# A change to a kernel

A Trainium2 kernel in raw Bass for eight cores. Each change is traced through the code before it is run; then its result is given, and at the end why.

## The inputs

From the reference program:

~~~python
D_MODEL = 1024
BATCH = 4
SEQ = 4096
DEPTH = 4
DEC_BATCH = 8
DEC_SEQ = 32
PAST_LEN = 1024
CHUNK = 64
N_MIXERS = 2
N_SGU_LAYERS = (DEPTH + 1) // 2
N_CONV_LAYERS = DEPTH // 2
SGU_CHUNK = 128
SGU_HEADS = 4
D_SGU_FFN = 6 * D_MODEL
D_SGU = D_SGU_FFN // 2
SGU_HEAD_DIM = D_SGU // SGU_HEADS
CONV_WIDTH = 31
CONV_STATE = CONV_WIDTH - 1
D_FF = -(-8 * D_MODEL // (3 * 256)) * 256
RMS_EPS = 1e-6
LN_EPS = 1e-5
kernel_name = "streaming_gmlp_conformer_conv_hybrid"
def setup_inputs(seed: int = 0) -> dict:
    key = jax.random.key(seed)
    ks = jax.random.split(key, 32)
    f32 = jnp.float32
    def nrm(k, shape, scale):
        return jax.random.normal(k, shape, f32) * scale
    def gain(k, shape):
        return 1.0 + 0.02 * jax.random.normal(k, shape, f32)
    return {
        "x_prompt": nrm(ks[0], (BATCH, SEQ, D_MODEL), 1.0),
        "x_sample": nrm(ks[1], (DEC_BATCH, DEC_SEQ, D_MODEL), 1.0),
        "state_conv": nrm(ks[2], (N_CONV_LAYERS, DEC_BATCH, CONV_STATE, D_MODEL), 0.5),
        "norm_mix_g": gain(ks[3], (DEPTH, D_MODEL)),
        "norm_ffn_g": gain(ks[4], (DEPTH, D_MODEL)),
        "norm_final_g": gain(ks[5], (D_MODEL,)),
        "sgu_w_in": nrm(ks[6], (N_SGU_LAYERS, D_MODEL, D_SGU_FFN), D_MODEL ** -0.5),
        "sgu_b_in": nrm(ks[7], (N_SGU_LAYERS, D_SGU_FFN), 0.02),
        "sgu_ln_g": gain(ks[8], (N_SGU_LAYERS, D_SGU)),
        "sgu_ln_b": nrm(ks[9], (N_SGU_LAYERS, D_SGU), 0.02),
        "sgu_w_s": nrm(ks[10], (N_SGU_LAYERS, SGU_HEADS, SGU_CHUNK, SGU_CHUNK), 0.5 * SGU_CHUNK ** -0.5),
        "sgu_b_s": gain(ks[11], (N_SGU_LAYERS, SGU_HEADS, SGU_CHUNK)),
        "sgu_w_out": nrm(ks[12], (N_SGU_LAYERS, D_SGU, D_MODEL), D_SGU ** -0.5),
        "sgu_b_out": nrm(ks[13], (N_SGU_LAYERS, D_MODEL), 0.02),
        "conv_w_pw1": nrm(ks[14], (N_CONV_LAYERS, D_MODEL, 2 * D_MODEL), D_MODEL ** -0.5),
        "conv_b_pw1": nrm(ks[15], (N_CONV_LAYERS, 2 * D_MODEL), 0.02),
        "conv_w_dw": nrm(ks[16], (N_CONV_LAYERS, CONV_WIDTH, D_MODEL), CONV_WIDTH ** -0.5),
        "conv_b_dw": nrm(ks[17], (N_CONV_LAYERS, D_MODEL), 0.02),
        "conv_ln_g": gain(ks[18], (N_CONV_LAYERS, D_MODEL)),
        "conv_ln_b": nrm(ks[19], (N_CONV_LAYERS, D_MODEL), 0.02),
        "conv_w_pw2": nrm(ks[20], (N_CONV_LAYERS, D_MODEL, D_MODEL), D_MODEL ** -0.5),
        "conv_b_pw2": nrm(ks[21], (N_CONV_LAYERS, D_MODEL), 0.02),
        "ffn_w_gate": nrm(ks[22], (DEPTH, D_MODEL, D_FF), D_MODEL ** -0.5),
        "ffn_w_up": nrm(ks[23], (DEPTH, D_MODEL, D_FF), D_MODEL ** -0.5),
        "ffn_w_down": nrm(ks[24], (DEPTH, D_FF, D_MODEL), D_FF ** -0.5),
    }
~~~

## The kernel

This version passes the check below. Parts that the changes do not touch are left out, as marked.

~~~python
import numpy as np
from contextlib import ExitStack
import concourse.bass as bass
import concourse.mybir as mybir
from concourse.bass_utils import run_bass_kernel_spmd
F32 = mybir.dt.float32
BF16 = mybir.dt.bfloat16
AF = mybir.ActivationFunctionType
ALU = mybir.AluOpType
NCORES = 8
D = 1024
KC = 8
DEPTH = 4
DSGU = 3072
DFF = 2816
ST_COLS = [(0, 1152), (1152, 1088)]
T_ALL = 2240
MAIN1 = 1024
# ... lines 19 to 25 stand in the diff
SLOT = 4096
NSLOT = 3
NUG = 8
PP_LAYOUT = {}
_off = 0
for _name, _n in [("mixg", 32), ("ffng", 32), ("fing", 8), ("binu", 48), ("lng", 48), ("lnb", 48),
                  ("bout", 16), ("bpw1", 32), ("bdwq", 64), ("clng", 16), ("clnb", 16),
# ... lines 33 to 37 left out
    def then_inc(self, sem, n):
        return self
# ... lines 40 to 59 left out
    def wait_ge(self, sem, value):
        if self.raw is not None and self.seen.get(sem.name, 0) < value:
            self.seen[sem.name] = value
            self.raw.wait_ge(sem, value)
# ... lines 64 to 69 left out
    def tick(self, key):
        self.n += self.step
        self.value[key] = self.n
        return self.sem, self.step
    def at(self, key):
        return self.sem, self.value.get(key, 0)
    def last(self):
        return self.sem, self.n
def build_program():
    nc = bass.Bass("TRN2", target_bir_lowering=False)
    def din(name, shape):
        return nc.dram_tensor(name, list(shape), F32, kind="ExternalInput").ap()
    def dout(name, shape):
        return nc.dram_tensor(name, list(shape), F32, kind="ExternalOutput").ap()
# ... lines 84 to 105 left out
    d_in = nc.dram_tensor("glu_by_phase", [KC, 128, 4, max(NT)], BF16, kind="Internal").ap()
    d_out = nc.dram_tensor("conv_by_phase", [KC, 4, 128, max(NO)], F32, kind="Internal").ap()
    with ExitStack() as es:
# ... lines 109 to 112 left out
        BIG = sb("BIG", [128, 30720], BF16)
        AUX = sb("AUX", [128, 15872], BF16)
        RING = sb("RING", [128, NSLOT, SLOT], BF16)
        SQ = sb("SQ", [128, 2, KC, 384], BF16)
        FT = sb("FT", [128, 6, 384], F32)
# ... lines 118 to 126 left out
        TAIL = sb("TAIL", [128, 2, KC * 4, 8], BF16)
        STATS = sb("STATS", [128, 10, 6, 6], F32)
        MV = sb("MV", [128, 10, 2], F32)
        SC = sb("SC", [128, 4, 10], F32)
        EPS = sb("EPS", [128, 2], F32)
        FLAG = sb("FLAG", [128, 1], F32)
        ps = es.enter_context(nc.psum_tensor("ps", [128, 8, 512], F32))
        VS = SQ[:].rearrange("p a k n -> p (a k n)")[:, 0:2 * DSGU].bitcast(F32)
        VN = BIG[:, 0:10 * DSGU].rearrange("p (c n) -> p c n", n=DSGU)
# ... lines 136 to 141 stand in the diff
        SQL = SQ[:].rearrange("p a k n -> p (a k n)")[:, 0:5 * 1120].rearrange("p (c n) -> p c n", n=1120)
        YS = [AUX[:, 0:6144].bitcast(F32).rearrange("p (c n) -> p c n", n=384),
              AUX[:, 6144:12288].bitcast(F32).rearrange("p (c n) -> p c n", n=384),
              BIG[:, 0:6144].bitcast(F32).rearrange("p (c n) -> p c n", n=384)]
        UG = AUX[:, 0:NUG * 1152].rearrange("p (c n) -> p c n", n=1152)
        BV = AUX[:, 9216:9216 + 2 * DSGU].bitcast(F32)
        CB = BV.rearrange("p (c n) -> p c n", n=128)
# ... lines 149 to 157 stand in the diff
        def squares_of(kc):
            return SQL[:, kc] if kc < 5 else SQE[:, kc - 5]
        def pcol(name, idx):
            o = PP_LAYOUT[name] + idx
            return PPS[:, o:o + 1]
        def count(name, step=1):
            return Count(nc, es, name, step)
        c_mm = count("mm_done")
        c_sq = count("squares")
# ... lines 167 to 173 left out
        c_tail = count("tail_copied")
        c_cc = count("conv_evicted")
        c_lna = count("ln_scalars_act")
# ... lines 177 to 181 left out
        c_glu = count("glu")
# ... lines 183 to 188 left out
        c_vs = count("v_sample")
        c_cb = count("mix_bias")
        c_mixf = count("mix_affine")
        c_gated = count("u_gated")
        c_padz = count("pad_zeroed")
        c_flag = count("glu_flagged")
        c_cs = count("conv_bf16")
# ... lines 196 to 201 stand in the diff
        d_y = {(tt, kc): count("d_y%d_%d" % (tt, kc), 16) for tt in range(3) for kc in range(KC)}
        d_ring = [count("d_ring%d" % i, 16) for i in range(NSLOT)]
# ... lines 204 to 210 stand in the diff
        d_bv = [count("d_bv%d" % i, 16) for i in range(6)]
        d_gb = [count("d_gb0", 16), count("d_gb1", 16)]
        d_v = count("d_vout", 16)
# ... lines 214 to 220 stand in the diff
        load_no = {}
        load_parts = {}
        last_group = {}
        def bank(key):
            return group_no[key] % 8
        def tiles_of(st):
            T = ST_COLS[st][1]
# ... lines 228 to 274 left out
        def conv_cols(st, tt):
            first = ([0, 64, 160], [0, 96, 192])[st]
            return first[tt], (first + [NO[st]])[tt + 1] - first[tt]
        def out_parts(st, tt, c0, n):
            nm = whole(st, tt, n)
            parts = [(c0, nm, conv_cols(st, tt)[0])]
# ... lines 281 to 283 left out
        LN_MEAN, LN_RSTD = (0, 1, 4), (2, 3, 5)
# ... lines 285 to 292 left out
        def wait_bank(e, key):
            g = len(group_no)
            group_no[key] = g
            if g - 8 in freed_by:
                e.wait_ge(*freed_by[g - 8])
            return g % 8
# ... lines 299 to 307 left out
        def pe_stats(e, st, site, tiles, tt):
            c0, n = tiles[tt]
            key = ("norm", st, site, tt)
            b = wait_bank(e, key)
            for kc in range(KC):
                e.wait_ge(*c_sq.at((st, site, tt, kc)))
                mm = e.matmul(ps[:, b, 0:n], lhsT=ONES[:, :], rhs=SQ[:, tt % 2, kc, 0:n],
                              start=(kc == 0), stop=(kc == KC - 1))
            mm.then_inc(*c_mm.tick(key))
        def ring_view(s, off, kc, n):
            return RING[:, s or 0, off:off + kc * n].rearrange("p (k n) -> p k n", n=n)
        def pe_sgu(e, st, layer, t_v, tiles):
# ... lines 320 to 322 left out
            for nb in range(6):
                for i, (ci, cc0, rows, tt) in enumerate(chunks):
                    if nb == 0 and i == 2:
                        pe_stats(e, st, site, t_v, 2)
# ... lines 327 to 334 left out
                    mm.then_inc(*c_mm.tick(key))
                    if nb == 1 and i == 0:
                        pe_rowsum(e, st, l)
            for what, idx in SGU_ORDER:
# ... lines 339 to 342 left out
                else:
                    for m, tt in wo_order(idx):
                        if idx == 3 and tt > 0 and m == 3:
                            pe_stats(e, st, ("f", layer), tiles, tt - 1)
                        pe_wo(e, st, l, idx, tiles, m, tt)
        def pe_rowsum(e, st, l):
# ... lines 349 to 354 left out
            mm.then_inc(*c_mm.tick(key))
        def pe_u(e, st, l, dc, tiles):
            for tt, (c0, n) in enumerate(tiles):
# ... lines 358 to 365 left out
                mm.then_inc(*c_mm.tick(key))
        def pe_mix(e, st, l, dc, tiles, chunks):
            hd = dc // 6
            for tt, (c0, n) in enumerate(tiles):
# ... lines 370 to 375 left out
                mm.then_inc(*c_mm.tick(key))
        def pe_wo(e, st, l, hd, tiles, m, tt):
# ... lines 378 to 383 left out
            for kc in range(6):
                dc = hd * 6 + kc
                e.wait_ge(*c_gated.at((st, l, dc, tt)))
                mm = e.matmul(ps[:, b, 0:n], lhsT=w[:, kc, off:off + 128], rhs=UG[:, dc % NUG, c0:c0 + n],
                              start=(kc == 0), stop=(kc == 5))
            mm.then_inc(*c_mm.tick(key))
        def pe_conv(e, st, layer, tiles_c1, tiles):
            l = layer // 2
            site = ("m", layer)
            for m2 in range(4):
                for tt, (c0, n) in enumerate(tiles_c1):
                    for j in range(2):
                        m = m2 * 2 + j
                        if m == 1 and tt == 0:
                            pe_stats(e, st, site, tiles_c1, 2)
                        for half in range(2):
# ... lines 400 to 407 left out
                            mm.then_inc(*c_mm.tick(key))
            for gi in range(32):
                kc, g = gi // 4, gi % 4
                key = ("conv", st, l, gi)
                b = wait_bank(e, key)
                e.wait_ge(*d_xi[kc % 2].at((st, l, kc)))
# ... lines 414 to 436 stand in the diff
            w = ring_view(s, 0, 8, 512)
            off = (m % 4) * 128
            e.wait_ge(*c_hc.at((st, l, kc, tt)))
            mm = e.matmul(ps[:, b, 0:n], lhsT=w[:, kc, off:off + 128], rhs=hA[:, kc, c0:c0 + n],
                          start=(kc == 0), stop=(kc == KC - 1))
            if kc == KC - 1:
                mm.then_inc(*c_mm.tick(key))
        def pe_ln(e, st, l, tt, q, kc, b):
            t0, k = conv_cols(st, tt)
            if q == 0:
                e.wait_ge(*c_cs.at((st, l, kc)))
                src = CB16[st][:, kc]
            else:
                e.wait_ge(*c_sq.at((st, ("ln", l), kc)))
                src = squares_of(kc)[:, 0:4 * NO[st]]
            mm = e.matmul(ps[:, b, 0:4 * k].rearrange("p (q n) -> p q n", q=4), lhsT=ONES[:, :],
                          rhs=src.rearrange("p (q n) -> p q n", q=4)[:, :, t0:t0 + k],
                          start=(kc == 0), stop=(kc == KC - 1))
            if kc == KC - 1:
                mm.then_inc(*c_mm.tick(("ln", st, l, tt, q)))
        def pe_ffn(e, st, layer, tiles):
            site = ("f", layer)
            for mb in range(11):
                for tt, (c0, n) in enumerate(tiles):
                    for j in range(2):
                        if mb == 0 and tt == 0 and j == 1:
                            pe_stats(e, st, site, tiles, 2)
                        for half in range(2):
                            key = ("gu", st, layer, mb * 2 + j, tt, half)
                            b = wait_bank(e, key)
                            s = wait_weights(e, ("wgu", st, layer, mb), key)
# ... lines 468 to 472 left out
                            mm.then_inc(*c_mm.tick(key))
            for m, tt in DOWN_ORDER:
                if m == KC - 1 and tt > 0:
                    pe_stats(e, st, next_site(("f", layer)), tiles, tt - 1)
# ... lines 477 to 481 left out
                for kc in range(22):
                    e.wait_ge(*c_glu.at(("a", st, layer, kc, tt)))
                    mm = e.matmul(ps[:, b, 0:n], lhsT=w[:, kc, :], rhs=A_[:, kc, c0:c0 + n],
                                  start=(kc == 0), stop=(kc == 21))
                mm.then_inc(*c_mm.tick(key))
        def prog_pe(e):
            e.wait_ge(*c_cst.at("ones"))
            for st in range(NST):
                plan, t_final = tiles_of(st)
                pe_stats(e, st, ("m", 0), plan[0][0], 0)
                pe_stats(e, st, ("m", 0), plan[0][0], 1)
# ... lines 493 to 499 left out
                pe_stats(e, st, ("z", DEPTH), t_final, 2)
        def act_square(e, st, site, tiles, tt, kc):
            c0, n = tiles[tt]
            if tt == 2:
                e.wait_ge(*c_mm.at(("norm", st, site, 0)))
            wait_x(e, st, site, kc, tt)
            e.activation(out=SQ[:, tt % 2, kc, 0:n], in_=xA[:, kc, c0:c0 + n],
                         func=AF.Square).then_inc(*c_sq.tick((st, site, tt, kc)))
        def act_rstd(e, st, site, tiles, tt):
            c0, n = tiles[tt]
            key = ("norm", st, site, tt)
            e.wait_ge(*c_mm.at(key))
# ... lines 512 to 514 left out
            e.activation(out=FT[:, tt % 2, 0:n], in_=ps[:, bank(key), 0:n], func=AF.Ln, scale=1.0 / D,
# ... lines 516 to 518 left out
            e.activation(out=FT[:, 2 + tt % 2, 0:n], in_=FT[:, tt % 2, 0:n], func=AF.Exp,
                         scale=-0.5).then_inc(*c_rstd.tick((st, site, tt)))
        def act_norm_by_tile(e, st, site, tiles, first=0, end=3):
# ... lines 522 to 528 left out
        def act_sgu(e, st, layer, t_v, tiles):
# ... lines 530 to 534 left out
            for nb in range(6):
                for i, (ci, cc0, rows, tt) in enumerate(chunks):
# ... lines 537 to 544 left out
                    if nb == 1 and i == 0:
                        rs = ("rs", st, l)
                        e.wait_ge(*c_mm.at(rs))
                        e.wait_ge(*c_wsm.at((st, l, 3)))
                        e.activation(out=RSB, in_=ps[:, bank(rs), :], func=AF.Copy).then_inc(*c_rs.tick(rs))
# ... lines 550 to 557 left out
            for dc in range(24):
                for tt, (c0, n) in enumerate(tiles):
                    key = ("u", st, l, dc, tt)
                    e.wait_ge(*c_mm.at(key))
                    if dc < NUG:
                        e.wait_ge(*c_vg.at(("v", st, l, 5, chunks[-1][0])))
                    else:
                        e.wait_ge(*c_mm.at(("wo", st, l, (dc - NUG) // 6, KC - 1, tt)))
                    e.activation(out=UG[:, dc % NUG, c0:c0 + n], in_=ps[:, bank(key), 0:n], func=AF.Gelu_apprx_tanh,
                                 bias=pcol("binu", l * 24 + dc)).then_inc(*c_ug.tick(key))
                    free_bank(key, c_ug.at(key))
            if st == 1:
                e.wait_ge(*d_v.at(l))
            act_norm_by_tile(e, st, ("f", layer), tiles)
        def act_conv(e, st, layer, tiles_c1, tiles):
# ... lines 573 to 579 stand in the diff
                             func=AF.Copy).then_inc(*c_past.tick(("sample", st, l)))
            for m2 in range(4):
                for tt, (c0, n) in enumerate(tiles_c1):
                    for j in range(2):
                        m = m2 * 2 + j
                        key = ("pw1", st, l, m, tt, 1)
                        e.wait_ge(*c_mm.at(key))
                        e.wait_ge(*c_glu.at(c_gate.n - 1))
# ... lines 588 to 603 stand in the diff
                if gi % 4 == 2 and gi >= 6:
                    act_conv_square(e, st, l, gi // 4 - 1)
            e.activation(out=SC[:, 1, 0:1], in_=EPS[:, 1:2], func=AF.Ln)
            act_conv_square(e, st, l, KC - 1)
            act_ln_mean(e, st, l, 0)
            act_ln_mean(e, st, l, 1)
            act_ln_rstd(e, st, l, 0)
            act_ln_mean(e, st, l, 2)
            act_ln_rstd(e, st, l, 1)
            act_ln_rstd(e, st, l, 2)
            act_silu(e, st, l, tiles, 0)
# ... lines 615 to 618 left out
        def wait_conv_out(e, st, l, kc):
            e.wait_ge(*d_co[kc % 2].at((st, l, kc)))
        def act_conv_square(e, st, l, kc):
            wait_conv_out(e, st, l, kc)
            e.activation(out=squares_of(kc)[:, 0:4 * NO[st]], in_=CC[st][:, kc, :],
                         func=AF.Square).then_inc(*c_sq.tick((st, ("ln", l), kc)))
        def act_ln_mean(e, st, l, tt):
            t0, k = conv_cols(st, tt)
            n = 4 * k
            key = ("ln", st, l, tt, 0)
            mean, rstd = FT[:, LN_MEAN[tt], 0:n], FT[:, LN_RSTD[tt], 0:n]
            e.wait_ge(*c_mm.at(key))
            e.activation(out=mean, in_=ps[:, bank(key), 0:n], func=AF.Copy,
                         scale=1.0 / D).then_inc(*c_lna.tick((st, l, tt, "mean")))
            e.activation(out=rstd, in_=ps[:, bank(key), 0:n], func=AF.Square,
                         scale=1.0 / D).then_inc(*c_lna.tick((st, l, tt, "mean2")))
            free_bank(key, c_lna.at((st, l, tt, "mean2")))
        def act_ln_rstd(e, st, l, tt):
            t0, k = conv_cols(st, tt)
            rstd = FT[:, LN_RSTD[tt], 0:4 * k]
            e.wait_ge(*c_lnd.at((st, l, tt, "var")))
            e.activation(out=rstd, in_=rstd, func=AF.Ln, bias=EPS[:, 1:2]).then_inc(
                *c_lna.tick((st, l, tt, "log")))
            e.wait_ge(*c_lna.at((st, l, tt, "log")))
            e.activation(out=rstd, in_=rstd, func=AF.Exp, scale=-0.5).then_inc(
                *c_lna.tick((st, l, tt, "rstd")))
        def act_silu(e, st, l, tiles, tt):
            c0, n = tiles[tt]
            for kc in range(KC):
                e.wait_ge(*c_lnm.at((st, l, tt, kc)))
                for col, w, t0 in out_parts(st, tt, c0, n):
                    h = e.activation(out=hA[:, kc, col:col + w].rearrange("p (t q) -> p q t", q=4),
                                     in_=CC[st][:, kc, :].rearrange("p (q n) -> p q n", q=4)[:, :, t0:t0 + w // 4],
                                     func=AF.Silu, scale=pcol("clng", l * 8 + kc), bias=pcol("clnb", l * 8 + kc))
                h.then_inc(*c_hc.tick((st, l, kc, tt)))
        def act_ffn(e, st, layer, tiles):
            for mb in range(11):
                for tt, (c0, n) in enumerate(tiles):
                    for j in range(2):
                        key = ("gu", st, layer, mb * 2 + j, tt, 0)
                        e.wait_ge(*c_mm.at(key))
                        e.wait_ge(*c_glu.at(c_gate.n - 1))
                        e.activation(out=FT[:, 4 + c_gate.n % 2, 0:n], in_=ps[:, bank(key), 0:n],
# ... lines 662 to 699 left out
        def dve_h(e, st, site, tiles, tt, kcs):
            kind, layer = site
            c0, n = tiles[tt]
            e.wait_ge(*c_rstd.at((st, site, tt)))
            if kind == "z" and st == 1:
                e.wait_ge(*d_cst[0].at(1))
                e.wait_ge(*d_cst[1].at(1))
            for kc in kcs:
                wait_x(e, st, site, kc, tt)
                e.scalar_tensor_tensor(
                    out=YS[tt][:, kc, 0:n] if kind == "z" else hA[:, kc, c0:c0 + n], in0=xA[:, kc, c0:c0 + n],
                    scalar=pcol(GAIN[kind], (layer % DEPTH) * KC + kc), in1=FT[:, 2 + tt % 2, 0:n],
                    op0=ALU.mult, op1=ALU.mult).then_inc(*c_h.tick((st, site, tt, kc)))
        def dve_sgu_first(e, st, l):
            e.wait_ge(*d_ws.at((st, l)))
            e.wait_ge(*d_const[1].at("mask"))
            if (st, l) != (0, 0):
                e.wait_ge(*c_mm.at(("mix", st if l else 0, 1 - l, 23, 2)))
# ... lines 718 to 720 left out
        def dve_sgu(e, st, layer, t_v, tiles):
# ... lines 722 to 727 left out
            for g, (nb, i, ci, cc0, rows, tt) in enumerate(groups):
# ... lines 729 to 731 left out
                e.wait_ge(*c_mm.at(key))
                e.wait_ge(*d_bv[nb].at((st, l)))
# ... lines 734 to 757 left out
            for hd in range(4):
                for mc in range(6):
                    dc = hd * 6 + mc
                    for tt, (c0, n) in enumerate(tiles):
                        key = ("mix", st, l, dc, tt)
                        par = c_mixf.n % 2
                        e.wait_ge(*c_mm.at(key))
                        e.wait_ge(*c_cb.at((st, l, dc)))
                        if c_gated.n >= 2:
                            e.wait_ge(c_gated.sem, c_gated.n - 1)
                        parts = mix_parts(st, c0, n)
                        for w in (32, 128):
                            at = [p[0] for p in parts if p[4] == w]
                            if at:
                                i0 = parts[0][3] if w == 32 else 0
                                a, k = at[0], len(at)
                                mf = e.scalar_tensor_tensor(
                                    out=FT[:, 4 + par, a:a + k * w].rearrange("p (a i) -> p a i", i=w),
# ... lines 776 to 783 left out
                        e.tensor_tensor(out=UG[:, dc % NUG, c0:c0 + n], in0=FT[:, 4 + par, 0:n],
                                        in1=UG[:, dc % NUG, c0:c0 + n],
                                        op=ALU.mult).then_inc(*c_gated.tick((st, l, dc, tt)))
# ... lines 787 to 790 left out
                for m, tt in wo_order(hd):
                    if hd == 3 and tt > 0 and 3 <= m < 7:
                        dve_h(e, st, ("f", layer), tiles, tt - 1, (2 * m - 6, 2 * m - 5))
                    dve_wo(e, st, layer, tiles, hd, m, tt)
            dve_h(e, st, ("f", layer), tiles, 2, range(KC))
# ... lines 796 to 807 left out
        def dve_cb(e, st, l, hd):
            e.wait_ge(*c_vb.at(("v", st, l, 2 if hd < 2 else 5, 9 if st == 1 else 8)))
            e.wait_ge(*c_rs.at(("rs", st, l)))
            e.wait_ge(*d_bs.at((st, l)))
# ... lines 812 to 815 left out
        def dve_wo(e, st, layer, tiles, hd, m, tt):
# ... lines 817 to 819 left out
            e.wait_ge(*c_mm.at(key))
# ... lines 821 to 840 left out
        def dve_conv(e, st, layer, tiles_c1, tiles):
            l = layer // 2
            glu0 = c_glu.n
            e.wait_ge(*c_mm.at(("dn", st, layer - 1, KC - 1, 2)))
            if st == 0 and l == 1:
                e.memset(GSTA[st][:, :, 0:8], 0.0).then_inc(*c_padz.tick((st, l)))
            for m2 in range(4):
                for tt, (c0, n) in enumerate(tiles_c1):
                    for j in range(2):
# ... lines 850 to 853 left out
                        f = 4 + c_glu.n % 2
                        e.wait_ge(*c_gate.at(("pw1", st, l, m, tt, 1)))
                        e.wait_ge(*c_mm.at(key))
                        t0 = (c0 - 96) // 4 if st == 0 else 8 + c0 // 4
                        last = e.scalar_tensor_tensor(
                            out=GST[st][:, m, :, t0:t0 + nm // 4],
                            in0=ps[:, b, 0:nm].rearrange("p (t r) -> p r t", r=4), scalar=pcol("bpw1", l * 16 + m),
                            in1=FT[:, f, 0:nm].rearrange("p (t r) -> p r t", r=4), op0=ALU.add, op1=ALU.mult)
                        if n > nm:
                            e.scalar_tensor_tensor(
                                out=GST[st][:, m, :, 280:288],
                                in0=ps[:, b, nm:nm + 32].rearrange("p (t r) -> p r t", r=4),
                                scalar=pcol("bpw1", l * 16 + m),
                                in1=FT[:, f, nm:nm + 32].rearrange("p (t r) -> p r t", r=4),
# ... lines 868 to 872 left out
                            e.scalar_tensor_tensor(
                                out=CST[:, m, 0:30], in0=ps[:, b, main_end - 30:main_end],
                                scalar=pcol("bpw1", l * 16 + m), in1=FT[:, f, main_end - 30:main_end],
                                op0=ALU.add, op1=ALU.mult)
                            last = e.scalar_tensor_tensor(
                                out=CST[:, m, 30:62], in0=ps[:, b, nm:nm + 32], scalar=pcol("bpw1", l * 16 + m),
                                in1=FT[:, f, nm:nm + 32], op0=ALU.add, op1=ALU.mult)
                        last.then_inc(*c_glu.tick(c_glu.n + 1))
                        c_glu.value[("pd", st, l, m, tt)] = c_glu.n
                        if n > nm:
                            c_glu.value[("pds", st, l, m)] = c_glu.n
                        free_bank(key, c_glu.at(("pd", st, l, m, tt)))
                        if (st, l, tt) == (0, 0, 0):
                            e.wait_ge(*c_glu.at(("pd", st, l, m, tt)))
# ... lines 887 to 892 stand in the diff
                if gi + NTW < 32:
                    dve_conv_weights(e, st, l, gi + NTW)
                if gi % 4 == 2 and gi >= 6:
                    dve_conv_copy(e, st, l, gi // 4 - 1)
            dve_conv_copy(e, st, l, KC - 1)
            dve_ln_var(e, st, l, 0)
            dve_ln_sub(e, st, l, 0, range(3))
            dve_ln_var(e, st, l, 1)
            dve_ln_sub(e, st, l, 0, range(3, KC))
            dve_ln_var(e, st, l, 2)
            dve_ln_mul(e, st, l, 0, range(KC))
            for m in range(KC):
                dve_ln_sub(e, st, l, 1, (m,))
# ... lines 906 to 918 stand in the diff
            if gi >= NTW:
                e.wait_ge(*c_mm.at(("conv", st, l, gi - NTW)))
            e.tensor_tensor(out=TW[:, gi % NTW].rearrange("p d (c q) -> p d c q", q=4),
                            in0=WTG[:, gi].to_broadcast([128, 9, 32, 4]), in1=SAMEB.to_broadcast([128, 9, 32, 4]),
# ... lines 923 to 930 stand in the diff
            c0, n = tiles[tt]
            key = ("pw2", st, l, m, tt)
            e.wait_ge(*c_mm.at(key))
            e.wait_ge(*c_x.at(("ffn", st, layer - 1, m, tt)))
            e.scalar_tensor_tensor(
                out=xA[:, m, c0:c0 + n], in0=ps[:, bank(key), 0:n], scalar=pcol("bpw2", l * 8 + m),
# ... lines 937 to 939 left out
        def dve_ln_var(e, st, l, tt):
            t0, k = conv_cols(st, tt)
            n = 4 * k
            key = ("ln", st, l, tt, 1)
            var = FT[:, LN_RSTD[tt], 0:n]
            e.wait_ge(*c_mm.at(key))
            e.wait_ge(*c_lna.at((st, l, tt, "mean2")))
            e.scalar_tensor_tensor(out=var, in0=ps[:, bank(key), 0:n], scalar=1.0 / D, in1=var,
                                   op0=ALU.mult, op1=ALU.subtract).then_inc(*c_lnd.tick((st, l, tt, "var")))
            free_bank(key, c_lnd.at((st, l, tt, "var")))
        def dve_ln_sub(e, st, l, tt, kcs):
            t0, k = conv_cols(st, tt)
            mean = FT[:, LN_MEAN[tt], 0:4 * k].rearrange("p (q n) -> p q n", q=4)
            for kc in kcs:
                c = CC[st][:, kc, :].rearrange("p (q n) -> p q n", q=4)[:, :, t0:t0 + k]
                e.wait_ge(*c_sq.at((st, ("ln", l), kc)))
                e.wait_ge(*c_cs.at((st, l, kc)))
                e.wait_ge(*c_lna.at((st, l, tt, "mean")))
                e.tensor_tensor(out=c, in0=c, in1=mean, op=ALU.subtract).then_inc(*c_lns.tick((st, l, tt, kc)))
        def dve_ln_mul(e, st, l, tt, kcs):
            t0, k = conv_cols(st, tt)
# ... lines 961 to 967 stand in the diff
            for mb in range(11):
                for tt, (c0, n) in enumerate(tiles):
                    for j in range(2):
                        mc = mb * 2 + j
                        key = ("gu", st, layer, mc, tt, 1)
                        e.wait_ge(*c_mm.at(key))
                        e.wait_ge(*c_gate.at(("gu", st, layer, mc, tt, 0)))
                        if layer % 2 == 0:
                            e.wait_ge(*c_mm.at(("mix", st, layer // 2, 23, 2)))
                        else:
                            e.wait_ge(*c_hc.at((st, layer // 2, KC - 1, 2)))
                        e.tensor_tensor(out=A_[:, mc, c0:c0 + n], in0=ps[:, bank(key), 0:n],
                                        in1=FT[:, 4 + c_glu.n % 2, 0:n], op=ALU.mult).then_inc(
                                            *c_glu.tick(c_glu.n + 1))
                        c_glu.value[("a", st, layer, mc, tt)] = c_glu.n
                        free_bank(key, c_glu.at(("a", st, layer, mc, tt)))
# ... lines 984 to 986 left out
            for m, tt in DOWN_ORDER:
                if m == KC - 1 and tt > 0:
                    dve_h(e, st, site, tiles, tt - 1, range(4))
                c0, n = tiles[tt]
                key = ("dn", st, layer, m, tt)
                e.wait_ge(*c_mm.at(key))
# ... lines 993 to 996 left out
                if m == KC - 1 and tt > 0:
                    dve_h(e, st, site, tiles, tt - 1, range(4, KC))
            if layer == DEPTH - 1:
                e.wait_ge(*c_mm.at(("dn", st, layer, KC - 1, 2)))
            dve_h(e, st, site, tiles, 2, range(KC))
        def prog_dve(e):
# ... lines 1003 to 1009 left out
            for st in range(NST):
                plan, t_final = tiles_of(st)
                dve_sgu_first(e, st, 0)
                for tt in range(3):
                    dve_h(e, st, ("m", 0), plan[0][0], tt, range(KC))
# ... lines 1015 to 1021 left out
        def ring_load(e, key, parts):
            r = len(load_no)
            load_no[key] = r
            s = r % NSLOT
            if r >= NSLOT:
                before = [k for k, i in load_no.items() if i == r - NSLOT][0]
                e.wait_ge(*c_mm.at(last_group.get(before)))
            off = 0
            for src in parts:
                k, n = src.shape
# ... lines 1032 to 1037 stand in the diff
                    l = layer // 2
                    if layer % 2 == 0:
                        for nb in range(6):
                            ring_load(e, ("wv", st, l, nb), [w_in[l, :, DSGU + nb * 512:DSGU + (nb + 1) * 512]])
                        for what, idx in SGU_ORDER:
                            if what == "u" and idx % 2 == 0:
                                ring_load(e, ("wu", st, l, idx // 2), [w_in[l, :, idx * 128:idx * 128 + 256]])
# ... lines 1045 to 1048 left out
                    else:
                        if st + l > 0:
                            e.wait_ge(*c_tw.at((st if l else 0, 1 - l, 31)))
                        e.dma_start(out=WT[:], in_=wt_d[l]).then_inc(*d_wt.tick((st, l)))
                        for m2 in range(4):
                            ring_load(e, ("wp1", st, l, m2), [w_pw1[l, :, m2 * 256:(m2 + 1) * 256],
                                                              w_pw1[l, :, D + m2 * 256:D + (m2 + 1) * 256]])
# ... lines 1056 to 1061 stand in the diff
                        ring_load(e, ("wd", st, layer, m), [w_down[layer, :, m * 128:(m + 1) * 128]])
        def sp_sgu(e, st, l):
            layer = 2 * l
            first = (st, l) == (0, 0)
            ps_, pl_ = (st, 0) if l else (0, 1)
            if first:
                e.wait_ge(*c_cst.at("same"))
            else:
                e.wait_ge(*c_cb.at((ps_, pl_, 23)))
            e.dma_start(out=WSF[:], in_=wsT_d[l]).then_inc(*d_ws.tick((st, l)))
            e.dma_start(out=BSB[:].rearrange("p h i -> p (h i)"),
                        in_=bs_d[l].partition_broadcast(128)).then_inc(*d_bs.tick((st, l)))
            if not first:
                e.wait_ge(*c_mm.at(("conv", ps_, pl_, 31)))
                e.wait_ge(*c_gated.at((ps_, pl_, 23, 2)))
# ... lines 1077 to 1085 left out
            if st == 1:
# ... lines 1087 to 1092 left out
                        e.dma_start(out=GB[0:32, q, :],
                                    in_=row[l, nb * 512:(nb + 1) * 512].partition_broadcast(32)).then_inc(
                                        *d_gb[q].tick((l, nb)))
                e.wait_ge(*c_vs.at((st, l, 5, 1)))
                e.dma_start(out=vout[l], in_=VS[0:32, :]).then_inc(*d_v.tick(l))
        def sp_bias(e, st, l, nb):
            e.dma_start(out=BV[:, nb * 512:(nb + 1) * 512],
# ... lines 1100 to 1124 stand in the diff
            e.wait_ge(*c_flag.at((st, l, kc, 0)))
            e.wait_ge(*c_padz.at((st, l)))
            e.wait_ge(*c_past.at(("prompt", st, l)))
            e.wait_ge(*c_past.at(("sample", st, l)))
            if st == 1:
                e.wait_ge(*c_glu.at(("pds", st, l, kc)))
            if kc > 0:
                e.wait_ge(*d_gi.at((st, l, kc - 1)))
# ... lines 1133 to 1141 stand in the diff
            e.dma_start(out=PPS[:], in_=pp_d).then_inc(*d_const[0].tick("pp"))
            e.dma_start(out=MASK[:], in_=mask_d).then_inc(*d_const[1].tick("mask"))
            e.dma_start(out=WSF[:, 0, :], in_=same_d).then_inc(*d_const[2].tick("same"))
            e.dma_start(out=FLAG[:], in_=flag_d).then_inc(*d_const[3].tick("flag"))
            e.dma_start(out=PASTF[:], in_=pastT).then_inc(*d_const[4].tick("pastf"))
            for st in range(NST):
                g0, T = ST_COLS[st]
                for tt, (c0, n) in enumerate([(0, 384), (384, 384), (768, T - 768)]):
                    for kc in range(KC):
                        if st == 1:
                            e.wait_ge(*c_h.at((0, ("z", DEPTH), tt, kc)))
                            e.wait_ge(*c_sq.at((0, ("z", DEPTH), tt, kc)))
# ... lines 1154 to 1166 left out
            for c in list(d_y.values()) + d_cst + [d_v]:
# ... lines 1168 to 1286 left out
~~~

## The check

Each version is built for the chip and then run in the instruction-level simulator with its race detector on. The run must end, and the outputs must be finite and agree with the reference within bounds. A version can fail by a data race, a semaphore race, a deadlock, NaN or inf, wrong values, a read of memory that it has not written, or a refusal by the build. The simulator fills memory that was never written with NaN and refuses most reads of bytes that still belong to an earlier tile.

## Change 1, to the kernel above

~~~diff
--- before.py
+++ after.py
@@ -19,7 +19,7 @@
 OWN = [(0, 2080), (2080, 4096)]
 NT = [264, 288]
 NO = [256, 280]
-NTW = 7
+NTW = 9
 NST = 2
 RMS_EPS = 1e-6
 LN_EPS = 1e-5
@@ -136,6 +136,7 @@
         A_ = BIG[:, 0:22 * 1152].rearrange("p (c n) -> p c n", n=1152)
         GST = [BIG[:, 0:KC * 4 * n].rearrange("p (c r n) -> p c r n", c=KC, r=4) for n in NT]
         GSTA = [BIG[:, 0:KC * 4 * n].rearrange("p (c n) -> p c n", n=n) for n in NT]
+        XT = [BIG[:, 0:KC * 4 * n].rearrange("p (c g n) -> p c g n", c=KC, g=4) for n in NT]
         CB16 = [BIG[:, 0:KC * 4 * NT[i]].rearrange("p (c n) -> p c n", c=KC)[:, :, 0:4 * NO[i]] for i in range(2)]
         CC = [BIG[:, 9216:9216 + 2 * KC * 4 * n].bitcast(F32).rearrange("p (c n) -> p c n", c=KC) for n in NO]
         SQE = BIG[:, 27136:27136 + 3 * 1120].rearrange("p (c n) -> p c n", n=1120)
@@ -149,9 +150,8 @@
         VT = AUX[:, 0:3 * 1024].bitcast(F32).rearrange("p (c n) -> p c n", n=512)
         GB = FT[:, 0:3, :].rearrange("p a n -> p (a n)")[:, 0:1024].rearrange("p (c n) -> p c n", n=512)
         RSB = WSF[:].rearrange("p h i -> p (h i)")
-        XT = AUX[:, 0:2304].rearrange("p (b g n) -> p b g n", b=2, g=4)
-        CO = AUX[:, 2304:6784].bitcast(F32).rearrange("p (b g n) -> p b g n", b=2, g=4)
-        TW = AUX[:, 6784:6784 + NTW * 1152].rearrange("p (b d m) -> p b d m", b=NTW, d=9)
+        CO = AUX[:, 0:4480].bitcast(F32).rearrange("p (b g n) -> p b g n", b=2, g=4)
+        TW = AUX[:, 4480:4480 + NTW * 1152].rearrange("p (b d m) -> p b d m", b=NTW, d=9)
         CST = AUX[:, 14880:14880 + 2 * KC * 62].bitcast(F32).rearrange("p (c n) -> p c n", n=62)
         WTG = WT[:].rearrange("p (g d x q) -> p g d x q", g=32, d=9, x=1)
         SAMEB = SAME[:].rearrange("p (x c q) -> p x c q", x=1, q=4)
@@ -196,6 +196,7 @@
         c_tw = count("conv_weights")
         c_lnd = count("ln_scalars_dve")
         c_lns = count("ln_sub")
+        c_lnp = count("ln_sub_pool")
         c_lnm = count("ln_mul")
         d_const = [count("d_const%d" % i, 16) for i in range(5)]
         d_x = {(tt, kc): count("d_x%d_%d" % (tt, kc), 16) for tt in range(3) for kc in range(KC)}
@@ -204,7 +205,7 @@
         d_wt = count("d_wt", 16)
         d_xi = [count("d_xi%d" % i, 16) for i in range(2)]
         d_gi = count("d_glu_out", 16)
-        d_cw = count("d_conv_out", 16)
+        d_cw = [count("d_conv_out%d" % i, 16) for i in range(2)]
         d_co = [count("d_co%d" % i, 16) for i in range(2)]
         d_ws = count("d_ws", 16)
         d_bs = count("d_bs", 16)
@@ -214,7 +215,7 @@
         d_cst = [count("d_cst0", 16), count("d_cst1", 16)]
         every = [c_mm, c_sq, c_ln, c_rstd, c_vg, c_ug, c_rs, c_gate, c_past, c_tail, c_cc, c_lna,
                  c_hc, c_cst, c_wsm, c_vb, c_vln, c_vrs, c_h, c_glu, c_x, c_vst, c_vsc, c_vn, c_vs, c_cb, c_mixf,
-                 c_gated, c_padz, c_flag, c_cs, c_tw, c_lnd, c_lns, c_lnm, d_ws, d_bs, d_v, d_wt, d_gi, d_cw] + d_bv + d_xi + d_co \
+                 c_gated, c_padz, c_flag, c_cs, c_tw, c_lnd, c_lns, c_lnp, c_lnm, d_ws, d_bs, d_v, d_wt, d_gi] + d_cw + d_bv + d_xi + d_co \
             + d_const + d_ring + d_gb + d_cst + list(d_x.values()) + list(d_y.values())
         group_no = {}
         freed_by = {}
@@ -414,23 +415,26 @@
                 e.wait_ge(*c_tw.at((st, l, gi)))
                 for d in range(9):
                     mm = e.matmul(ps[:, b, 0:NO[st]], lhsT=TW[:, gi % NTW, d, :],
-                                  rhs=XT[:, kc % 2, g, d:d + NO[st]], start=(d == 0), stop=(d == 8))
+                                  rhs=XT[st][:, kc, g, d:d + NO[st]], start=(d == 0), stop=(d == 8))
                 mm.then_inc(*c_mm.tick(key))
             ln_banks = {(tt, q): wait_bank(e, ("ln", st, l, tt, q)) for tt in range(3) for q in range(2)}
-            for tt in range(3):
-                for q in range(2):
-                    for kc in range(KC - 1):
+            for kc in range(KC):
+                for tt in range(3):
+                    for q in range(2):
                         pe_ln(e, st, l, tt, q, kc, ln_banks[tt, q])
-            for tt in range(3):
-                for q in range(2):
-                    pe_ln(e, st, l, tt, q, KC - 1, ln_banks[tt, q])
             for tt, (c0, n) in enumerate(tiles):
-                banks = [wait_bank(e, ("pw2", st, l, m, tt)) for m in range(KC)]
-                for kc in range(KC):
-                    for m in range(KC):
-                        pe_pw2(e, st, l, m, tt, kc, banks[m], c0, n)
-                if tt > 0:
-                    pe_stats(e, st, ("f", layer), tiles, tt - 1)
+                if tt == 0:
+                    banks = [wait_bank(e, ("pw2", st, l, m, 0)) for m in range(KC)]
+                    for kc in range(KC):
+                        for m in range(KC):
+                            pe_pw2(e, st, l, m, tt, kc, banks[m], c0, n)
+                    continue
+                for m in range(KC):
+                    if m == 6:
+                        pe_stats(e, st, ("f", layer), tiles, tt - 1)
+                    b = wait_bank(e, ("pw2", st, l, m, tt))
+                    for kc in range(KC):
+                        pe_pw2(e, st, l, m, tt, kc, b, c0, n)
         def pe_pw2(e, st, l, m, tt, kc, b, c0, n):
             key = ("pw2", st, l, m, tt)
             s = wait_weights(e, ("wp2", st, l, m // 4), key)
@@ -573,7 +577,7 @@
             l = layer // 2
             e.wait_ge(*c_mm.at(("dn", st, layer - 1, KC - 1, 2)))
             if st == 1:
-                e.wait_ge(*c_tail.at((0, l)))
+                e.wait_ge(*c_tail.at((0, l, KC - 1)))
                 e.activation(out=GSTA[st][:, :, 0:8], in_=TAIL[:, l, :, :],
                              func=AF.Copy).then_inc(*c_past.tick(("prompt", st, l)))
                 e.activation(out=GSTA[st][:, :, 272:280], in_=PASTF[:, l, :, :],
@@ -588,16 +592,11 @@
                         e.activation(out=FT[:, 4 + c_gate.n % 2, 0:n], in_=ps[:, bank(key), 0:n], func=AF.Sigmoid,
                                      bias=pcol("bpw1", l * 16 + 8 + m)).then_inc(*c_gate.tick(key))
                         free_bank(key, c_gate.at(key))
-            if st == 0:
-                for m in range(KC):
-                    e.wait_ge(*c_glu.at(("pd", st, l, m, 2)))
-                e.activation(out=TAIL[:, l, :, :], in_=GSTA[st][:, :, 256:264],
-                             func=AF.Copy).then_inc(*c_tail.tick((st, l)))
             for gi in range(32):
                 key = ("conv", st, l, gi)
                 e.wait_ge(*c_mm.at(key))
                 if gi >= 8:
-                    e.wait_ge(*d_cw.at((st, l, gi // 4 - 2)))
+                    e.wait_ge(*d_cw[gi // 4 % 2].at((st, l, gi // 4 - 2)))
                 e.activation(out=CO[:, gi // 4 % 2, gi % 4, 0:NO[st]], in_=ps[:, bank(key), 0:NO[st]], func=AF.Identity,
                              bias=pcol("bdwq", l * 32 + gi)).then_inc(*c_cc.tick((st, l, gi)))
                 free_bank(key, c_cc.at((st, l, gi)))
@@ -887,6 +886,10 @@
                             e.tensor_scalar(out=GST[st][:, m, :, 0:8], in0=GST[st][:, m, :, 0:8],
                                             scalar1=FLAG[:, 0:1], scalar2=None, op0=ALU.mult).then_inc(
                                                 *c_flag.tick((st, l, m, tt)))
+                        if st == 0 and tt == 2:
+                            e.wait_ge(*c_glu.at(("pd", st, l, m, tt)))
+                            e.tensor_copy(out=TAIL[:, l, 4 * m:4 * m + 4, :],
+                                          in_=GST[st][:, m, :, 256:264]).then_inc(*c_tail.tick((st, l, m)))
                         if c_glu.n - glu0 <= NTW:
                             dve_conv_weights(e, st, l, c_glu.n - glu0 - 1)
             for gi in range(32):
@@ -906,13 +909,11 @@
                 dve_ln_mul(e, st, l, 1, (m,))
             for m in range(KC):
                 dve_pw2(e, st, layer, tiles, m, 0)
-                dve_ln_sub(e, st, l, 2, (m,))
-                dve_ln_mul(e, st, l, 2, (m,))
+            dve_ln_mul(e, st, l, 2, range(KC))
             for tt in (1, 2):
                 for m in range(KC):
-                    if 3 <= m < 7:
-                        dve_h(e, st, ("f", layer), tiles, tt - 1, (2 * m - 6, 2 * m - 5))
                     dve_pw2(e, st, layer, tiles, m, tt)
+                dve_h(e, st, ("f", layer), tiles, tt - 1, range(KC))
             dve_h(e, st, ("f", layer), tiles, 2, range(KC))
         def dve_conv_weights(e, st, l, gi):
             e.wait_ge(*d_wt.at((st, l)))
@@ -923,8 +924,7 @@
                             op=ALU.mult).then_inc(*c_tw.tick((st, l, gi)))
         def dve_conv_copy(e, st, l, kc):
             wait_conv_out(e, st, l, kc)
-            e.wait_ge(*d_xi[kc % 2].at((st, l, kc)))
-            e.wait_ge(*c_tail.at((st, l)))
+            e.wait_ge(*c_mm.at(("conv", st, l, 4 * kc + 3)))
             e.tensor_copy(out=CB16[st][:, kc], in_=CC[st][:, kc, :]).then_inc(*c_cs.tick((st, l, kc)))
         def dve_pw2(e, st, layer, tiles, m, tt):
             l = layer // 2
@@ -961,7 +961,10 @@
             rstd = FT[:, LN_RSTD[tt], 0:4 * k].rearrange("p (q n) -> p q n", q=4)
             for kc in kcs:
                 c = CC[st][:, kc, :].rearrange("p (q n) -> p q n", q=4)[:, :, t0:t0 + k]
-                e.wait_ge(*c_lns.at((st, l, tt, kc)))
+                if tt < 2:
+                    e.wait_ge(*c_lns.at((st, l, tt, kc)))
+                else:
+                    e.wait_ge(*c_lnp.at((st, l, kc)))
                 e.wait_ge(*c_lna.at((st, l, tt, "rstd")))
                 e.tensor_tensor(out=c, in0=c, in1=rstd, op=ALU.mult).then_inc(*c_lnm.tick((st, l, tt, kc)))
         def dve_ffn(e, st, layer, tiles):
@@ -1032,6 +1035,15 @@
                 e.dma_start(out=ring_view(s, off, k // 128, n),
                             in_=src.rearrange("(k p) n -> p k n", p=128)).then_inc(*d_ring[s].tick(key))
                 off += k // 128 * n
+        def pool_ln_sub(e, st, l):
+            t0, k = conv_cols(st, 2)
+            mean = FT[:, LN_MEAN[2], 0:4 * k].rearrange("p (q n) -> p q n", q=4)
+            for kc in range(KC):
+                c = CC[st][:, kc, :].rearrange("p (q n) -> p q n", q=4)[:, :, t0:t0 + k]
+                e.wait_ge(*c_sq.at((st, ("ln", l), kc)))
+                e.wait_ge(*c_cs.at((st, l, kc)))
+                e.wait_ge(*c_lna.at((st, l, 2, "mean")))
+                e.tensor_tensor(out=c, in0=c, in1=mean, op=ALU.subtract).then_inc(*c_lnp.tick((st, l, kc)))
         def prog_pool(e):
             for st in range(NST):
                 for layer in range(DEPTH):
@@ -1056,6 +1068,8 @@
                         for s in range(2):
                             ring_load(e, ("wp2", st, l, s), [w_pw2[l, :, s * 512:(s + 1) * 512]])
                     for mb in range(11):
+                        if layer % 2 == 1 and mb == 1:
+                            pool_ln_sub(e, st, l)
                         ring_load(e, ("wgu", st, layer, mb), [w_gate[layer, :, mb * 256:(mb + 1) * 256],
                                                               w_up[layer, :, mb * 256:(mb + 1) * 256]])
                     for m in range(KC):
@@ -1100,25 +1114,30 @@
                         in_=binv_d[l, nb * 512:(nb + 1) * 512].partition_broadcast(128)).then_inc(
                             *d_bv[nb].tick((st, l)))
         def sp_conv_out(e, st, l):
-            for kc in range(2):
+            for kc in range(4):
                 sp_glu(e, st, l, kc)
                 sp_conv_in(e, st, l, kc)
             if st == 1:
                 e.wait_ge(*c_glu.at(("pd", st, l, KC - 1, 2)))
                 e.dma_start(out=convT[:, l, 0, :, :], in_=CST[:, :, 0:30]).then_inc(*d_cst[0].tick(l))
                 e.dma_start(out=convT[:, l, 1, :, :], in_=CST[:, :, 32:62]).then_inc(*d_cst[1].tick(l))
-            for kc in range(2, KC):
+            for kc in range(4, KC):
                 sp_glu(e, st, l, kc)
+                sp_conv_in(e, st, l, kc)
             for kc in range(KC):
-                if kc + 2 < KC:
-                    sp_conv_in(e, st, l, kc + 2)
                 e.wait_ge(*c_cc.at((st, l, 4 * kc + 3)))
                 e.dma_start(out=d_out[kc, :, :, 0:NO[st]].rearrange("g p n -> p g n"),
-                            in_=CO[:, kc % 2, :, 0:NO[st]]).then_inc(*d_cw.tick((st, l, kc)))
-                e.wait_ge(*d_cw.at((st, l, kc)))
-                e.dma_start(out=CC[st][:, kc, :].rearrange("p (q n) -> p q n", q=4),
-                            in_=d_out[kc, :, :, 0:NO[st]].rearrange("g (c q) n -> (g c) q n", q=4)).then_inc(
-                                *d_co[kc % 2].tick((st, l, kc)))
+                            in_=CO[:, kc % 2, :, 0:NO[st]]).then_inc(*d_cw[kc % 2].tick((st, l, kc)))
+                if kc > 0:
+                    sp_conv_back(e, st, l, kc - 1)
+            sp_conv_back(e, st, l, KC - 1)
+        def sp_conv_back(e, st, l, kc):
+            e.wait_ge(*d_cw[kc % 2].at((st, l, kc)))
+            if kc >= 2:
+                e.wait_ge(*d_co[kc % 2].at((st, l, kc - 2)))
+            e.dma_start(out=CC[st][:, kc, :].rearrange("p (q n) -> p q n", q=4),
+                        in_=d_out[kc, :, :, 0:NO[st]].rearrange("g (c q) n -> (g c) q n", q=4)).then_inc(
+                            *d_co[kc % 2].tick((st, l, kc)))
         def sp_glu(e, st, l, kc):
             for tt in range(3):
                 e.wait_ge(*c_glu.at(("pd", st, l, kc, tt)))
@@ -1133,9 +1152,10 @@
             e.dma_start(out=d_in[kc, :, :, 0:NT[st]], in_=GST[st][:, kc, :, :]).then_inc(*d_gi.tick((st, l, kc)))
         def sp_conv_in(e, st, l, kc):
             e.wait_ge(*d_gi.at((st, l, kc)))
+            e.wait_ge(*c_tail.at((st, l, kc)))
             if kc >= 2:
-                e.wait_ge(*c_mm.at(("conv", st, l, 4 * kc - 5)))
-            e.dma_start(out=XT[:, kc % 2, :, 0:NT[st]],
+                e.wait_ge(*d_xi[kc % 2].at((st, l, kc - 2)))
+            e.dma_start(out=XT[st][:, kc, :, :],
                         in_=d_in[kc, :, :, 0:NT[st]].rearrange("(g c) r n -> (c r) g n", g=4)).then_inc(
                             *d_xi[kc % 2].tick((st, l, kc)))
         def prog_sp(e):
~~~

### Trace

1. The diff in order.
- `NTW` goes 7 to 9: ring of conv weight slots in `TW`.
- `XT` moves from AUX (two slots) to BIG, one block per kc, on the same bytes as `GST`.
- `CO` moves to AUX 0:4480 and `TW` to AUX 4480 onward.
- New semaphore `c_lnp`; `d_cw` becomes a pair; `every` is updated.
- PE: `rhs` becomes `XT[st][:, kc, ...]`; LN sums loop kc outermost; pw2 tiles 1 and 2 become m-major, with `pe_stats` at m == 6.
- ACT: the `TAIL` copy leaves; the `c_tail` key gains kc; the eviction wait uses `d_cw[gi // 4 % 2]`.
- DVE: per-m `TAIL` copy, tile 2 subtraction removed, `dve_h` after each pw2 tile, new wait in `dve_conv_copy`, `dve_ln_mul` waits on `c_lnp` for tt 2.
- Pool: `pool_ln_sub` before the `wgu` mb 1 load.
- SP: conv inputs are issued earlier; each write-back goes one kc later through `sp_conv_back`; `sp_conv_in` has new waits.

2. AUX layout. `CO` needs 2·4·280 fp32 = 4480 bf16 elements, so it ends at 4480. `TW` ends at 4480 + 9·1152 = 14848, below `CST` at 14880, which ends at 14880 + 992 = 15872, the AUX size. No overlap. Pre-filled weights: `c_glu.n - glu0 <= NTW` covers gi 0 to 8, and the later call supplies gi + 9, up to 31 at gi 22. `if gi >= NTW: e.wait_ge(*c_mm.at(("conv", st, l, gi - NTW)))` protects slot reuse. Closed.

3. `XT` on `GST`. Can the incoming DMA overwrite glu data that is still needed? For st 0 block kc is 4·264 = 1056 elements in both views. `sp_conv_in` waits `d_gi.at((st, l, kc))`, so the DMA reading `GST` has landed in full, and `c_tail.at((st, l, kc))`, so the tail columns 256:264 have been copied. For st 1 `c_tail` has no such key and yields 0; no tail is copied there, and `CST` is computed from `ps`, not from `GST`. Before that, `sp_glu` waits for all three glu tiles of kc, for the flag multiply, `c_padz` and both `c_past` keys. Blocks 4 to 7 are disjoint from 0 to 3. The window d:d+NO with d at most 8 fits NT = NO + 8. Closed.

4. `CB16` uses the same block as `XT` of that kc. `dve_conv_copy` waits `c_mm.at(("conv", st, l, 4 * kc + 3))`, the last conv group reading block kc. The Trainium skill's TensorE page says matmuls complete in program order, so the four groups have finished reading. `CC` starts at 9216, past the largest block end 8·4·288 = 9216. Closed.

5. `d_xi` counts. With kc 2 and 0 on one semaphore, could kc 2's increments satisfy PE's wait for kc 0? `e.wait_ge(*d_xi[kc % 2].at((st, l, kc - 2)))` stands before the DMA of kc 2, so they cannot. `d_cw` parity: the DMA for kc 2 follows `sp_conv_back(0)` or later, which waited for `d_cw[0]` at kc 0. At kc = 2 the order is output DMA 2, then `sp_conv_back(1)`; `sp_conv_back(0)` ran in trip kc = 1. Closed for the counts.

6. The conv pipeline, traced for (st, l) = (0, 0). SP's trips:
- kc = 0: wait `c_cc.at((0, 0, 3))`, count 4; issue `CO` slot 0 to `d_out[0]`. `if kc > 0` is false, so no write-back.
- kc = 1: `e.wait_ge(*c_cc.at((st, l, 4 * kc + 3)))`, that is gi 7, count 8; issue the output of kc 1; only then `sp_conv_back(e, st, l, 0)`, whose DMA increments `d_co[0]` to 16.

So `d_co[0]` cannot reach 16 before `c_cc` reaches 8.

7. ACT's trips in `act_conv`. For each gi it waits for the conv group, evicts into `CO` and ticks `c_cc` by one. gi 0 to 5 give `c_cc` = 6; gi = 6 gives 7. The next lines of the same loop body are `if gi % 4 == 2 and gi >= 6:` and `act_conv_square(e, st, l, gi // 4 - 1)`. At gi = 6, 6 % 4 = 2 and 6 // 4 - 1 = 0, so the call is for kc = 0. Its first act is `wait_conv_out(e, st, l, kc)`, which is `e.wait_ge(*d_co[kc % 2].at((st, l, kc)))`: `d_co[0]` ≥ 16. This wait stands before trip gi = 7.

8. Does anything else release either side? `c_cc` ticks only in ACT's eviction, and count 8 needs gi 7, which ACT issues after the wait of step 7. `d_co[0]` is incremented only in `sp_conv_back`, called in SP's order after the wait for count 8. `wait_ge` skips a wait only when `seen` already holds a value that high; this is the first use of `d_co[0]`, value 16 against 0, so it is emitted. Could the key be missing and the wait be 0? The printed `at` returns 0 for an unknown key. The passing code already uses keys of later programs, such as PE's waits on `c_sq`, and `self.raw is not None` guards emission, which fits values gathered before the waits are emitted; the driver itself is left out. The old SP order issued the write-back of kc 0 in its own trip, after count 4 only, so this wait could be met at gi = 6. Now ACT waits for SP and SP waits for ACT.

9. DVE at the same point. At gi = 6 it issues weights 15, then `dve_conv_copy(0)` waits on the same `d_co[0]`. Group 7 on PE needs weights 7, already made, and `XT` block 1, already loaded. PE therefore goes on to group 7, but its result is never evicted. DVE is a victim, not part of the cycle.

10. Does something fail earlier? Before the stop, the new accesses are the tail copy, the `XT` loads and the moved slots. The tail copy waits for `c_glu` of its own m and tile 2 before reading, on DVE itself. `TW` and `CO` take bytes last used by `UG` and `BV`; both conv programs start after `c_mm.at(("dn", st, layer - 1, KC - 1, 2))`, later than the SGU matmuls. No earlier fault appears.

11. The remaining places. `pool_ln_sub` works on fp32 SBUF operands only, legal for GpSimd, which cannot touch PSUM. It waits for the square, the bf16 copy and the mean before overwriting `CC`, and `dve_ln_mul` waits for `c_lnp`. The `wgu` mb 0 load ahead of it reuses a `wp1` slot whose groups are finished, so no cycle is visible there. In pw2, PE runs `pe_stats` for tile tt - 1 at m = 6. The matching DVE updates belong to the previous tile, and DVE reaches them without needing m 6 or 7 of the current one. The kc-outer LN sums use six separate banks, so each start flag clears only its own group.

12. Weighing. The cycle of steps 6 to 8 is certain on every schedule and is met in the first conv layer of the first supertile, at gi = 6. ACT waits for the write-back of kc 0, while SP holds that write-back until ACT has evicted gi 7. No data fault precedes it, so the forecast is a deadlock.

Verdict before the run: it deadlocks (chance of passing: 3 in 100).

### Result

The version deadlocked.

~~~text
DeadlockException: Deadlock detected!
simulate(): machine quiescent with 5 timeline(s) still parked — deadlock:
  Core 0: SP waits for ACT, ACT waits for SP.
  Core 0: SP is stuck at I-42201 (EventSemaphore, just before kernel.py:1129): conv_evicted (Sem110) is 7 and must be >= 8. ACT I-29231 (Activation, kernel.py:600) would add 1, but comes 3 instructions after I-29228, where ACT is stuck; 120 more instructions would add to it.
  Core 0: ACT is stuck at I-29228 (EventSemaphore, just before kernel.py:622): d_co0 (Sem198) is 0 and must be >= 16. SP I-42204 (DMACopy, kernel.py:1138) would add 16, but comes 3 instructions after I-42201, where SP is stuck; 15 more instructions would add to it.
  Core 0: DVE is stuck at I-34667 (EventSemaphore, just before kernel.py:928): d_co0 (Sem198) is 0 and must be >= 16. SP I-42204 (DMACopy, kernel.py:1138) would add 16, but comes 3 instructions after I-42201, where SP is stuck; 15 more instructions would add to it.
  Core 0: PL is stuck at I-41447 (EventSemaphore, just before kernel.py:1046): squares (Sem101) is 72 and must be >= 73. ACT I-29229 (Activation, kernel.py:622) would add 1, but comes 1 instruction after I-29228, where ACT is stuck; 391 more instructions would add to it.
  Core 0: PE is stuck at I-4786 (EventSemaphore, just before kernel.py:417): conv_evicted (Sem110) is 7 and must be >= 8. ACT I-29231 (Activation, kernel.py:600) would add 1, but comes 3 instructions after I-29228, where ACT is stuck; 120 more instructions would add to it.
~~~

## Trying a fix

Steps 6 to 8 found it: SP waits for conv_evicted 8 (it is 7) before write-back 0, while ACT at gi = 6 waits for d_co0 16 (it is 0). Squares must trail by one more kc, keeping the delayed write-back; DVE, as step 9 holds, closes no cycle.

~~~diff
--- before.py
+++ after.py
@@ -601,7 +601,8 @@
                              bias=pcol("bdwq", l * 32 + gi)).then_inc(*c_cc.tick((st, l, gi)))
                 free_bank(key, c_cc.at((st, l, gi)))
-                if gi % 4 == 2 and gi >= 6:
-                    act_conv_square(e, st, l, gi // 4 - 1)
+                if gi % 4 == 2 and gi >= 10:
+                    act_conv_square(e, st, l, gi // 4 - 2)
             e.activation(out=SC[:, 1, 0:1], in_=EPS[:, 1:2], func=AF.Ln)
+            act_conv_square(e, st, l, KC - 2)
             act_conv_square(e, st, l, KC - 1)
             act_ln_mean(e, st, l, 0)
~~~

Square kc now follows eviction 4 * kc + 10, while its write-back needs only eviction 4 * kc + 7. The loop makes squares 0 to 5 and the two calls after it 6 and 7, so `c_sq` keeps its order and total. DVE's copy kc waits with weights up to 4 * kc + 15 made, enough for the needed groups. The main risk is a fault in the LN or pw2 part that the deadlock hid, or in left-out waits. Chance of passing: 83 in 100.

The patched version passed the check.

The run confirms that delaying ACT's squares is enough in the simulator, with DVE's copies unmoved and the delayed write-back kept; the patched version was not run on a chip. It cures the cycle with more delay than needed. "Squares must trail by one more kc" is false: one trip later, at gi = 7, eviction count 8 already frees SP. The try's formulas hold only up to group 31: squares 6 and 7 follow eviction 31, which both of their write-backs need, and DVE's weights end at 31.

## Why change 1 failed

The rule is in the code: each engine runs its own program in order, so two engines deadlock when each waits for something the other does later. The original kernel had the same ACT line, protected because SP brought kc 0 back in its own trip, after four evictions. A chip would hang too: the emitted waits form the cycle, and the Trainium skill's page on debugging hangs lists unsatisfiable waits as a cause.

The trace in hindsight. The forecast was right. Steps 6 to 8 decided it. Step 9 rightly calls DVE a victim. The message adds two more victims: PE, likely at the bank for group 15, and Pool, whose next square is ACT's instruction after its stuck wait. Step 8 rested in part on the left-out driver for whether the key yields a real value; the reported "must be >= 16" settles that. Step 10 also has left-out lines behind it, but no earlier fault was reported, and the patched version showed no second one.

To carry over. When a producer's step is made to wait for a later event, check at each consumer that its own wait for the step does not stand before an instruction which that event needs, directly or through other engines.
